# A change to a kernel

A Trainium2 kernel in Tile for eight cores. Each change is traced through the code before it is run; then its result is given, and at the end why.

## The inputs

From the reference program:

~~~python
D_MODEL = 1024
BATCH = 1
SEQ = 512
DEPTH = 1
GDN_HEADS = 8
GDN_HEAD_DIM = 64
GDN_WIDTH = GDN_HEADS * GDN_HEAD_DIM
GDN_CONV = 4
GDN_CHUNK = 64
RWKV_HEADS = 8
RWKV_HEAD_DIM = 64
RWKV_WIDTH = RWKV_HEADS * RWKV_HEAD_DIM
DECAY_LORA = 64
ICLR_LORA = 64
GATE_LORA = 160
RWKV_COLS = 3 * RWKV_WIDTH + DECAY_LORA + ICLR_LORA + GATE_LORA
IN_SIZES = (3 * GDN_WIDTH, GDN_WIDTH, GDN_HEADS, GDN_HEADS, RWKV_COLS, D_MODEL, D_MODEL)
D_IN = 3 * GDN_WIDTH + GDN_WIDTH + 2 * GDN_HEADS + RWKV_COLS + 2 * D_MODEL
D_FF = 2816
FFN_CONV = 3
NORM_EPS = 1e-6
LNX_EPS = 64e-5
kernel_name = "hybrid_gdn_rwkv7_convglu_adaln"
_first_inputs = setup_float32
_narrow_inputs = setup_float32
~~~

The reference program's inputs, by name, type and shape, before any split over the cores:

~~~text
x: bfloat16 [1, 512, 1024]
c: bfloat16 [1, 1024]
w_ada: bfloat16 [1, 1024, 6144]
b_ada: bfloat16 [1, 6144]
norm1_w: bfloat16 [1, 1024]
w_in: bfloat16 [1, 1024, 5936]
conv_gdn: bfloat16 [1, 4, 1536]
a_log: bfloat16 [1, 8]
dt_bias: bfloat16 [1, 8]
onorm_gdn: bfloat16 [1, 64]
w_branch_gdn: bfloat16 [1, 512, 1024]
mu_rwkv: bfloat16 [1, 1824]
w0: bfloat16 [1, 512]
w2: bfloat16 [1, 64, 512]
a0: bfloat16 [1, 512]
a2: bfloat16 [1, 64, 512]
g2: bfloat16 [1, 160, 512]
k_k: bfloat16 [1, 512]
k_a: bfloat16 [1, 512]
r_k: bfloat16 [1, 8, 64]
lnx_w: bfloat16 [1, 512]
lnx_b: bfloat16 [1, 512]
w_branch_rwkv: bfloat16 [1, 512, 1024]
w_out: bfloat16 [1, 1024, 1024]
norm2_w: bfloat16 [1, 1024]
w_ffn_in: bfloat16 [1, 1024, 5632]
conv_ffn: bfloat16 [1, 3, 2816]
w_ffn_out: bfloat16 [1, 2816, 1024]
norm_f_w: bfloat16 [1024]
~~~

## The kernel

This version passes the check below. Parts that the changes do not touch are left out, as marked.

~~~python
import math
import numpy as np
import ml_dtypes
import concourse.bass as bass
from concourse import mybir
BF = mybir.dt.bfloat16
F32 = mybir.dt.float32
U16 = mybir.dt.uint16
I32 = mybir.dt.int32
ACT = mybir.ActivationFunctionType
ALU = mybir.AluOpType
GROUPS = [list(range(8))]
CORES = ("core_a", "core_b", "hbm")
T = 512
D = 1024
NEG = -1.0e30
def input_shard_spec():
    return {
        "c": (None, CORES),
        "w_ada": (None, CORES, None),
        "k_k": (None, CORES),
        "k_a": (None, CORES),
        "r_k": (None, CORES, None),
        "lnx_w": (None, CORES),
        "lnx_b": (None, CORES),
        "conv_ffn": (None, None, CORES),
        "w_ffn_out": (None, CORES, None),
    }
def _constants():
    cols = {}
    parts = []
    at = [0]
    def add(name, m):
        a = np.zeros((128, m.shape[1]), np.float32)
        a[: m.shape[0]] = m
        cols[name] = (at[0], m.shape[1])
        at[0] += m.shape[1]
        parts.append(a)
    i = np.arange(128)
    s = np.arange(64)
    two = lambda m: np.concatenate([m, m], 0)
    add("ident", np.eye(128))
    pm = np.ones((128, 8))
    pm[:, 0] = 0.0
    add("first", pm)
    U = (s[:, None] <= s[None, :]).astype(np.float32)
# ... lines 47 to 55 left out
    for b in (1, 2, 4, 8, 16, 32):
# ... lines 57 to 59 left out
        add("mt%d" % b, two(-m.T))
    add("ph", ((i[:, None] % 64) == (i[None, :] % 64)) / 1024.0)
    return np.concatenate(parts, 1).astype(ml_dtypes.bfloat16), cols
def dump(nc, name, ap):
    return
def kernel(tc, ins, outs):
    nc = tc.nc
    ctab_np, ccols = _constants()
    ctab = nc.inline_tensor(ctab_np, name="ctab")
    NCC = ctab_np.shape[1]
    with tc.manual_schedule():
        _body(tc, nc, ins, outs, ctab, ccols, NCC)
def _body(tc, nc, ins, outs, ctab, ccols, NCC):
    mult, add, sub, mx = ALU.mult, ALU.add, ALU.subtract, ALU.max
    V, A, P, PE = nc.vector, nc.scalar, nc.gpsimd, nc.tensor
    with tc.sbuf_pool(name="sb", bufs=1) as sb, tc.psum_pool(name="ps", bufs=8) as pp:
        def st(shape, dt, name, tag=None):
            return sb.tile(shape, dt, name=name, tag=tag or name)
        def ps(name, dt=F32, cols=512):
            return pp.tile([128, cols], dt, name=name, tag="bank")
        nrs = [0]
        def rsqrt(x, scale, eps, p, n):
            nrs[0] += 1
            xe = st([p, n], F32, "rs_x%d" % nrs[0])
            y = st([p, n], F32, "rs_y%d" % nrs[0])
            t = st([p, n], F32, "rs_t%d" % nrs[0])
            V.tensor_scalar(xe[:], x, scale, eps, mult, add)
            V.tensor_scalar(y[:].bitcast(I32), xe[:].bitcast(I32), -0.5, float(0x5F3759DF), mult, add)
            for _ in range(2):
                V.tensor_tensor(t[:], y[:], y[:], mult)
                V.scalar_tensor_tensor(t[:], t[:], -0.5, xe[:], mult, mult)
                V.scalar_tensor_tensor(y[:], t[:], 1.5, y[:], add, mult)
            return y
        def mm(out, lhsT, rhs, start=True, stop=True):
            PE.matmul(out, lhsT, rhs, start=start, stop=stop, skip_group_check=True)
        wz = st([128, 512], BF, "wz", "G2")
        V.memset(wz[:], 0.0)
        cvec = st([128, 1], BF, "cvec")
        nc.sync.dma_start(out=cvec[:], in_=ins["c"][0, :].rearrange("(p o) -> p o", o=1))
        wada0 = st([128, 2048], BF, "wada0")
        nc.scalar.dma_start(out=wada0[:], in_=ins["w_ada"][0, :, 0:2048])
        NCA = ccols["U"][0]
        NCB = ccols["mt1"][0]
        cst = st([128, NCC], BF, "cst")
        nc.gpsimd.dma_start(out=cst[:, 0:NCA], in_=ctab[:, 0:NCA])
        pid = nc.sync.partition_id()
        xl = st([65, D], BF, "xl")
        nc.sync.dma_start(out=xl[1:65, :], in_=ins["x"][0, bass.ds(pid * 64, 64), :])
        nc.sync.dma_start(out=xl[0:1, :], in_=ins["x"][0, bass.ds((pid * 64 + 511) % 512, 1), :])
        def C(name, p0=0, p1=128):
            o, n = ccols[name]
            return cst[p0:p1, o : o + n]
        ident = C("ident")
        drow = st([67, 128], BF, "drow")
        V.memset(drow[64:67, :], 0.0)
# ... lines 115 to 121 left out
        w_in = ins["w_in"]
        def wload(dst, c0, n, dyn, eng=nc.sync):
            src = w_in[0, :, bass.ds(pid * dyn + c0, n)] if dyn else w_in[0, :, c0 : c0 + n]
            eng.dma_start(out=dst, in_=src.rearrange("(k p) c -> p k c", p=128))
        WL = st([128, 8, 384], BF, "WL")
        V.memset(WL[:, :, 288:384], 0.0)
# ... lines 128 to 145 left out
        th = st([128, 1], F32, "c_th")
        A.activation(th[:], cvec[:], ACT.Tanh, scale=0.5)
        cond = st([128, 1], BF, "cond")
        ones64 = st([128, 64], BF, "ones64")
# ... lines 150 to 172 left out
        def block(name, top, bot, n=128):
            t = st([128, n], BF, name)
            V.memset(t[:], 0.0)
            V.memset(t[0:64, 0:64], top)
            if bot:
                V.memset(t[64:128, 64:128], bot)
            return t
        bones = block("bones", 1.0, 1.0)
        bq = block("bq", 64.0, 0.0)
        bo64 = block("bo64", 1.0 / 64, 1.0 / 64)
        o1024 = st([128, 128], BF, "o1024")
        V.memset(o1024[:], 1.0 / 1024)
        raws = [st([128, T + 3], BF, "raw%d" % i) for i in range(3)]
        tts = [st([128, T], F32, "tt0"), st([128, T], F32, "tt1"), st([128, T], F32, "vt")]
        for i in range(3):
            V.memset(raws[i][:, 0:3], 0.0)
        RX = st([128, 8, 7, 64], BF, "RX")
        RXs = st([128, 8, 7, 64], BF, "RXs", "RXs")
        MS = st([128, 8, 4], F32, "MS")
        MSs = st([128, 8, 4], F32, "MSs")
        vr2 = st([4, 128], BF, "vr2")
        V.memset(vr2[:], 0.0)
        cfr = st([9, 128], BF, "cfr")
        V.memset(cfr[:], 0.0)
        mod_p = st([128, 48], F32, "mod_p")
        mod_g0 = st([128, 8, 16], F32, "mod_g0")
        mod_g1 = st([128, 8, 32], F32, "mod_g1")
        hT = [st([128, 2, 65], BF, "hT%d" % i) for i in range(4)]
        Hk = [st([128, 8, 2, 64], BF, "Hk%d" % i) for i in range(4)]
        gms = st([128, 8, 64], BF, "gms")
        G = st([128, 8, 64], BF, "G")
        gts = st([128, 8, 2, 64], BF, "gts")
        gtr = st([128, 8, 2, 64], BF, "gtr")
        Os = st([128, 8, 64], BF, "Os")
        Or = st([128, 8, 64], BF, "Or")
        h2s = st([128, 8, 64], BF, "h2s")
        fr = [st([128, 8, 64], BF, "fr%d" % j) for j in range(8)]
        ofs = st([128, 512], BF, "ofs")
        ofr = st([128, 8, 512], BF, "ofr")
        shared = [mod_g0, mod_g1, MS, gtr, Or, ofr] + Hk + fr
        with tc.collective(replica_groups=GROUPS, shared_outs=[t[:] for t in shared] + [RX[0:64, :, 1:3], RX[64:128, :, 2:7], G[64:128]], sems=30) as cc:
            nsem = [0]
            def send(dst, src, **kw):
                s = cc.sems[nsem[0]]
                nsem[0] += 1
                inc = cc.remote_dma_broadcast_einops(dst, src, remote_sem=s, **kw)
                cc.wait_inc(s, inc, acquire=[dst])
            def warm(n, cols=512):
                pwz = ps("pwz")
                for _ in range(n):
                    mm(pwz[:, 0:cols], wz[:, 0:128], wz[:, 0:cols])
            def sl(c):
                return slice(64 * c, 64 * c + 64)
            h3 = lambda t: t.rearrange("p (h t) -> p h t", h=8)
            c3 = lambda t: t[:].rearrange("p (c d) -> p c d", c=8)
            HV = [(0, 64), (64, 128)]
            warm(8)
            ss = st([65, 2], F32, "ss")
            junk = st([65, 2, 512], BF, "junk", "WU")
            A.activation(junk[:, 0, :], xl[:, 0:512], ACT.Square, accum_out=ss[:, 0:1])
            V.scalar_tensor_tensor(junk[:, 1, :], xl[:, 512:1024], 1.0, xl[:, 512:1024], mult, mult, accum_out=ss[:, 1:2])
            pm = ps("pm")
            for j in range(16):
                mm(pm[:, j : j + 1], wada0[:, 128 * j : 128 * j + 128], cond[:])
            warm(6)
            A.activation(mod_p[:, 0:16], pm[:, 0:16], ACT.Copy, scale=0.5)
            send(mod_g0[:], mod_p[:, 0:16], repeat="R p f -> S p R f")
            A.copy(WL[0:1, 0, 0:1], mod_p[0:1, 0:1])
            nc.scalar.dma_start(out=adt[:, 0, :], in_=ins["a_log"][:, :].to_broadcast([64, 8]))
            nc.scalar.dma_start(out=adt[:, 1, :], in_=ins["dt_bias"][:, :].to_broadcast([64, 8]))
            A.preload_act_table_set("natural_log_exp_and_others")
            wload(WL[:, :, 0:288], 2064 + 1536, 288, 0)
# ... lines 245 to 259 left out
            dr = st([65, 65], BF, "dr")
            V.tensor_scalar(dr[:], C("ident", 0, 65)[:, 0:65], rs[:], None, mult)
            pdr = ps("pdr", BF, 1024)
            PE.transpose(pdr[:, 0:67], drow[:], C("ident", 0, 67)[:, 0:67])
            dcol = st([128, 67], F32, "dcol")
            V.tensor_copy(dcol[:], pdr[:, 0:67])
            pt = [ps("pt%d" % i) for i in range(4)]
            for k in range(8):
                mm(pt[k // 2][:, 65 * (k % 2) : 65 * (k % 2) + 65], xl[:, 128 * k : 128 * k + 128], dr[:])
            warm(3)
            def modsum(dst, g, n, bias):
                V.tensor_reduce(dst, g[:].rearrange("p r f -> p f r"), mybir.AxisListType.X, add)
                V.tensor_tensor(dst, dst, bias, add)
            mod1 = st([128, 16], F32, "mod1")
            modsum(mod1[:], mod_g0, 16, dcol[:, 8:24])
# ... lines 275 to 299 left out
            for k in range(8):
                mm(pba[0:64, 0:16], hT[k // 2][:, k % 2, 1:65], Wba[:, k, :], start=(k == 0), stop=(k == 7))
            def lora(i0, i1):
                for k in range(8):
                    for i in range(i0, i1):
                        mm(plo[:, 65 * i : 65 * i + 65], WL[:, k, 128 * i : 128 * i + 128], hT[k // 2][:, k % 2, :], start=(k == 0 and i == 0), stop=(k == 7))
# ... lines 306 to 329 left out
            plo3 = plo[:, 0:195].rearrange("p (i t) -> p i t", i=3)
            def mix(i0, i1):
                n = i1 - i0
                V.tensor_tensor(lt[:, i0:i1], plo3[:, i0:i1, 0:64], dcol[:, 64 + i0 : 64 + i1].unsqueeze(2).to_broadcast([128, n, 64]), mult)
                V.tensor_tensor(lu[:, i0:i1], plo3[:, i0:i1, 1:65], mixw[:, i0:i1].unsqueeze(2).to_broadcast([128, n, 64]), mult)
                V.tensor_scalar(lt[:, i0:i1, 0], lt[:, i0:i1, 0], pmk[:], None, mult)
                V.tensor_tensor(lu[:, i0:i1], lu[:, i0:i1], lt[:, i0:i1], add)
            mix(0, 1)
            def sigm(dst, src, bias):
                A.activation(dst, src, ACT.Exp, scale=-1.0)
                A.activation(dst, dst, ACT.Ln, scale=2.0**-64, bias=tiny[0 : dst.shape[0]])
                A.activation(dst, dst, ACT.Exp, scale=-1.0, bias=bias)
            LR = st([128, 1, 64], BF, "LR")
            lth = st([128, 2, 64], F32, "lth")
            LRG = st([128, 2, 64], BF, "LRG")
# ... lines 345 to 369 left out
            def proj(p, W, n, k0, k1):
                for k in range(k0, k1):
                    mm(p[0:n, :].rearrange("p (r t) -> p r t", r=8), W[:, k, 0:n], Hk[k // 2][:, :, k % 2, :], start=(k == 0), stop=(k == 7))
            def conv4(raw, g, name):
                q = ps(name)
                for j in range(4):
                    mm(q[:], dg[:, 4 * g + j, :], raw[:, j : j + T], start=(j == 0), stop=(j == 3))
                return q
# ... lines 378 to 425 left out
            H = {}
            def owner_g2():
                pg = H["pg"] = ps("pg")
                for h in range(8):
                    mm(pg[64:128, sl(h)], g2a[:, sl(h)], LRG[:, 0, :], start=(h == 0), stop=False)
                    mm(pg[64:128, sl(h)], g2b[:, sl(h)], LRG[0:32, 1, :], start=False, stop=(h == 7))
            def owner_g3():
                A.copy(gms[64:128].rearrange("p h t -> p (h t)"), H["pg"][64:128, :])
                send(G[64:128], gms[64:128], rearrange="R p S f -> S p R f")
# ... lines 435 to 459 left out
            WG = st([128, 8, 256], BF, "WG")
# ... lines 461 to 463 left out
            WB = st([128, 8, D], BF, "WB")
            nc.sync.dma_start(out=WB[0:64], in_=ins["w_branch_gdn"][0, :, :].rearrange("(r p) c -> p r c", p=64))
            nc.sync.dma_start(out=WB[64:128], in_=ins["w_branch_rwkv"][0, :, :].rearrange("(r p) c -> p r c", p=64))
            WO = st([128, 8, D], BF, "WO")
            nc.sync.dma_start(out=WO[:], in_=ins["w_out"][0, :, :].rearrange("(k p) c -> p k c", p=128))
            WF = st([128, 8, 704], BF, "WF")
# ... lines 470 to 474 left out
            FT = [(0, 128), (128, 128), (256, 96)]
            WFO = st([128, 3, D], BF, "WFO", "RXs")
# ... lines 477 to 492 left out
            KN = st([128, T], BF, "KN")
            V.tensor_tensor(KN[:], sk[:], ri2[:], mult)
            ARQ = st([128, 3, T], BF, "ARQ")
            V.tensor_tensor(h3(ARQ[:, 0, :]), h3(KN[:]), RX[:, :, 3, :], mult)
            KB = st([128, T], BF, "KB")
# ... lines 498 to 502 left out
            LB = [[st([128, 4, 64], BF, "LB%d_%d" % (i, g)) for g in range(2)] for i in range(5)]
            LEV = (2, 4, 8, 16, 32)
# ... lines 505 to 509 left out
            RH = st([128, 8, 128], BF, "RH", "WL")
            VT = st([128, 8, 64], BF, "VT")
            KT = st([128, 8, 64], BF, "KT")
# ... lines 513 to 524 left out
            XT = []
# ... lines 526 to 535 left out
            for g in range(2):
                hc = slice(4 * g, 4 * g + 4)
                V.tensor_tensor(LA0[:, hc], pr0[g][:, 0:256].rearrange("p (c d) -> p c d", c=4), RX[:, hc, 1, :], mult)
                X = st([128, 4, 64], BF, "X%d" % g)
# ... lines 540 to 555 left out
            def pe_qnorm():
                H["pn1"] = ps("pn1")
                mm(H["pn1"][:], bq[0:64], sq1[0:64])
            def pe_v():
                H["vcv"] = conv4(raws[2], 2, "vcv")
            def pe_att():
                H["pr1"] = ps("pr1")
                for c in range(8):
                    mm(H["pr1"][0:64, sl(c)], KB[0:64, sl(c)], ARQ[0:64, 1, sl(c)])
                    mm(H["pr1"][64:128, sl(c)], KB[64:128, sl(c)], ARQ[64:128, 2, sl(c)])
            def pe_ak(i):
                p = H["pk%d" % i] = ps("pk%d" % i)
                for c in range(8):
                    mm(p[64:128, sl(c)], kt[64:128, sl(c)], ARQ[64:128, 2 * i, sl(c)])
            def pe_ta():
                ta_ = H["ta"] = ps("ta_")
                for c in range(8):
                    mm(ta_[0:64, sl(c)], KB[0:64, sl(c)], I64[0:64])
                    mm(ta_[64:128, sl(c)], ARQ[64:128, 0, sl(c)], I64[64:128])
            def pe_tk():
                tk = H["tk"] = ps("tk")
                for c in range(8):
                    mm(tk[0:64, sl(c)], KB[0:64, sl(c)], I64[0:64])
                    mm(tk[64:128, sl(c)], KB[64:128, sl(c)], dpc[64:128, c, :])
            def pe_tv():
                tv = H["tv"] = ps("tv")
                for c in range(8):
                    mm(tv[0:64, sl(c)], S3[0:64, sl(c)], C("cmat", 0, 64))
                    mm(tv[64:128, sl(c)], S3[64:128, sl(c)], C("cmat", 64, 128))
            def pe_tkd():
                tkd = H["tkd"] = ps("tkd")
                for c in range(8):
                    mm(tkd[64:128, sl(c)], kt[64:128, sl(c)], dpc[64:128, c, :])
            def pe_pav():
                H["pav"] = ps("pav")
                for c in range(8):
                    mm(H["pav"][64:128, sl(c)], AK0[64:128, c, :], VT[64:128, c, :])
            def pe_gate(i, k0, k1):
                if k0 == 0:
                    H["pgt%d" % i] = ps("pgt%d" % i)
                p = H["pgt%d" % i]
                for k in range(k0, k1):
                    mm(p[:].rearrange("p (r t) -> p r t", r=8), WG[:, k, 128 * i : 128 * i + 128], Hk[k // 2][:, :, k % 2, :], start=(k == 0), stop=(k == 7))
            def pe_bonus():
                H["pb"] = ps("pb")
                mm(H["pb"][64:128, :], rkm[64:128, :], rk2[64:128, :])
            def mod2_all():
                pm2 = ps("pm2")
                for j in range(32):
                    mm(pm2[:, j : j + 1], wada[:, 128 * j : 128 * j + 128], cond[:])
                V.tensor_scalar(mod_p[:, 16:48], pm2[:, 0:32], 0.5, None, mult)
                send(mod_g1[:], mod_p[:, 16:48], repeat="R p f -> S p R f")
            def act_qn():
                A.activation(ri1[:], H["pn1"][:], ACT.Ln, bias=cf[:, 2:3])
                A.activation(ri1[:], ri1[:], ACT.Exp, scale=-0.5)
            def pool_dpc():
                P.tensor_tensor(
                    dpc[64:128],
                    C("I64", 64, 128).unsqueeze(1).to_broadcast([64, 8, 64]),
                    MS[64:128, :, 3].unsqueeze(2).to_broadcast([64, 8, 64]),
                    mult,
                )
            def act_gate(i):
                A.activation(ge[i][:], H["pgt%d" % i][:], ACT.Exp, scale=-1.0)
                A.activation(ge[i][:], ge[i][:], ACT.Ln, scale=2.0**-64, bias=tiny[:])
                A.activation(gts[:, :, i, :], ge[i][:].rearrange("p (s t) -> p s t", s=8), ACT.Exp, scale=-1.0, bias=sb0[:])
            def inv_a(l, g):
                X, Xt = XT[g]
                py = ps("py")
                for i in range(4):
                    for p0, p1_ in HV:
                        mm(py[p0:p1_, sl(i)], LB[l][g][p0:p1_, i, :], X[p0:p1_, i, :])
                Yb = st([128, 4, 64], BF, "Yb%d_%d" % (g, l), "Yb%d" % g)
                A.copy(Yb[:].rearrange("p c d -> p (c d)"), py[:, 0:256])
                H["Yb%d" % g] = Yb
            def inv_b(l, g):
                X, Xt = XT[g]
                Yb = H["Yb%d" % g]
                flat = lambda t, p0, p1_: t[p0:p1_].rearrange("p c d -> p (c d)")
                pz2 = ps("pz2")
                pz1 = ps("pz1") if l < 4 else None
# ... lines 637 to 649 left out
                    for p0, p1_ in HV:
                        mm(pz2[p0:p1_, sl(i)], Yb[p0:p1_, i, :], Xt[p0:p1_, i, :], start=False)
                Xt2 = st([128, 4, 64], BF, "Xt%d_%d" % (g, l), "Xtn%d_%d" % (g, l % 2))
                V.tensor_copy(Xt2[:].rearrange("p c d -> p (c d)"), pz2[:, 0:256])
                XT[g] = (X2, Xt2)
            owner_g3()
            V.tensor_copy(raws[2][:, 3 : T + 3], p3[:])
            inv_a(0, 0)
            pool_dpc()
            inv_a(0, 1)
            V.tensor_tensor(S1[:], tts[1][:], qc[:], mult)
            P.tensor_tensor(sq1[0:64, :], S1[0:64, :], S1[0:64, :], mult)
            P.tensor_scalar(rkm[:], ones64[:], vc2[:, 2:3], 0.5, mult, mult)
            P.tensor_tensor(rk2[64:128, :], S1[64:128, :], kp[64:128, :], mult)
            P.tensor_scalar(cf[:, 7:8], vc2[:, 0:1], 0.5, None, mult)
            P.tensor_scalar(cf[:, 8:9], vc2[:, 1:2], 0.5, None, mult)
            P.memset(G2[0:64, :], 0.0)
            warm(1)
            inv_b(0, 0)
            inv_b(0, 1)
# ... lines 670 to 672 left out
            pe_ta()
            V.tensor_tensor(RH[:, :, 0:64], c3(H["ta"]), colb(1), mult)
            warm(1)
            inv_b(1, 0)
            inv_b(1, 1)
            sigm(tts[2][0:64, :], H["vcv"][0:64, :], sb0[0:64])
            pe_ak(0)
            V.tensor_tensor(AK0[64:128], c3(H["pk0"])[64:128], RX[64:128, :, 0, :], mult)
            p6 = ps("p6")
            proj(p6, W6, 64, 0, 2)
            inv_a(2, 0)
            inv_a(2, 1)
            V.tensor_tensor(S3[:], tts[2][:], H["vcv"][:], mult)
            proj(p6, W6, 64, 2, 4)
            inv_b(2, 0)
# ... lines 688 to 690 left out
            V.tensor_copy(VT[:].rearrange("p c d -> p (c d)"), H["tv"][:])
            V.tensor_tensor(Kd[:], c3(H["tk"]), colb(0), mult)
            pe_qnorm()
            inv_a(3, 0)
# ... lines 695 to 700 left out
            P.tensor_copy(RH[0:64, :, 64:128], VT[0:64])
            V.tensor_scalar(RH[64:128, :, 64:128], c3(H["pav"])[64:128], -1.0, None, mult)
            pe_tkd()
            proj(p6, W6, 64, 6, 8)
            inv_a(4, 0)
            inv_a(4, 1)
            pe_bonus()
            V.tensor_tensor(ARQ[:, 1, :], S1[:], ri1[:], mult)
            V.tensor_tensor(h3(ARQ[:, 2, :]), h3(ARQ[:, 1, :]), RX[:, :, 2, :], mult)
            warm(1)
            inv_b(4, 0)
            inv_b(4, 1)
# ... lines 713 to 715 left out
            WU = st([128, 8, 128], BF, "WU")
            for g in range(2):
                pw_ = ps("pw")
                for i in range(4):
                    c = 4 * g + i
                    for p0, p1 in HV:
                        mm(pw_[p0:p1, 128 * i : 128 * i + 128], XT[g][1][p0:p1, i, :], RH[p0:p1, c, :])
                dst = WU[:, 4 * g : 4 * g + 4, :].rearrange("p c d -> p (c d)")
                if g == 0:
                    A.copy(dst, pw_[:])
                else:
                    V.tensor_copy(dst, pw_[:])
            pe_att()
            pe_ak(1)
# ... lines 730 to 738 left out
            MT = st([128, 8, 64], BF, "MT")
            S = st([128, 8, 64], BF, "S")
            V.tensor_tensor(LA1[:], c3(H["pr1"]), RX[:, :, 1, :], mult)
            A.copy(MT[:, 1:4].rearrange("p c d -> p (c d)"), pmt[:, 64:256])
            V.tensor_copy(S[:, 1, :], pch[:, 0:64])
            A.copy(MT[:, 4:7].rearrange("p c d -> p (c d)"), pmt[:, 256:448])
            pe_gate(0, 0, 1)
            sigm(z1[:], p6[0:64, :], sb0[0:64])
            py = ps("pyo")
            def chain(c):
                for p0, p1 in HV:
                    mm(pch[p0:p1, sl(c)], MT[p0:p1, c, :], S[p0:p1, c, :], start=False)
                V.scalar_tensor_tensor(S[:, c + 1, :], S[:, c, :], MS[:, c, 3:4], pch[:, sl(c)], mult, add)
            def yintra(c):
                for p0, p1 in HV:
                    mm(py[p0:p1, sl(c)], WU[p0:p1, c, 64:128], LA1[p0:p1, c, :], start=(c == 0), stop=False)
                    if p0:
                        mm(py[p0:p1, sl(c)], VT[p0:p1, c, :], AK1[p0:p1, c, :], start=False, stop=False)
            def ystate(c):
                for p0, p1 in HV:
                    mm(py[p0:p1, sl(c)], S[p0:p1, c, :], QT[p0:p1, sl(c)], start=False)
            sqy = [st([128, 256], BF, "sqy%d" % h) for h in range(2)]
            riy = [st([128, 256], F32, "riy%d" % h) for h in range(2)]
            t1 = [st([128, 256], F32, "t1%d" % h) for h in range(2)]
            G1 = [st([128, 256], BF, "G1%d" % h) for h in range(2)]
            def ynorm1(h):
                hs = slice(256 * h, 256 * h + 256)
                A.activation(sqy[h][:], py[:, hs], ACT.Square)
                V.tensor_tensor(t1[h][:], py[:, hs], G1[h][:], mult)
                pms = ps("pms")
                mm(pms[:, 0:256], bo64[:], sqy[h][:])
                A.activation(riy[h][:], pms[:, 0:256], ACT.Ln, bias=cf[:, 3:4])
                A.activation(riy[h][:], riy[h][:], ACT.Exp, scale=-0.5)
            def ynorm2(h):
                hs = slice(256 * h, 256 * h + 256)
                V.tensor_tensor(t1[h][:], t1[h][:], riy[h][:], mult)
                V.tensor_tensor(Os[:].rearrange("p c t -> p (c t)")[:, hs], t1[h][:], G2[:, hs], add)
            pq = ps("pq")
            mm(pq[:], ident, ARQ[:, 2, :], start=True, stop=False)
            chain(1)
            V.tensor_tensor(AK1[64:128], c3(H["pk1"])[64:128], RX[64:128, :, 1, :], mult)
            for c in range(8):
                for p0, p1 in HV:
                    mm(pq[p0:p1, sl(c)], WU[p0:p1, c, 0:64], LA1[p0:p1, c, :], start=False, stop=(c == 7))
            QT = st([128, T], BF, "QT")
            chain(2)
            A.copy(QT[:], pq[:])
            yintra(0)
            yintra(1)
            pe_gate(0, 1, 2)
            V.tensor_tensor(bv[64:128, :], H["pb"][64:128, :], S3[64:128, :], mult)
            V.scalar_tensor_tensor(Gf[0:64, :], z1[:], 2.0, p6[0:64, :], mult, mult)
            chain(3)
            yintra(2)
            yintra(3)
            ystate(1)
            pe_gate(0, 2, 3)
            P.tensor_scalar(bv[64:128, :], bv[64:128, :], 0.5, cf[64:128, 8:9], mult, add)
            V.tensor_scalar(G1[0][:], Gf[:, 0:256], cf[:, 7:8], None, mult)
            chain(4)
            ystate(2)
            ystate(3)
            ynorm1(0)
            pe_gate(0, 3, 4)
            chain(5)
            V.tensor_scalar(G1[1][:], Gf[:, 256:512], cf[:, 7:8], None, mult)
            V.tensor_tensor(G2[64:128, :], bv[64:128, :], Gf[64:128, :], mult)
            yintra(4)
            yintra(5)
            pe_gate(0, 4, 5)
            chain(6)
            ynorm2(0)
            yintra(6)
            yintra(7)
            pe_gate(0, 5, 6)
            for c in range(4, 8):
                ystate(c)
            ynorm1(1)
            pe_gate(0, 6, 8)
            ynorm2(1)
            send(Or[:], Os[:], rearrange="R p S f -> S p R f")
            pe_gate(1, 0, 8)
            mod2_all()
            act_gate(0)
            act_gate(1)
            send(gtr[:], gts[:], rearrange="R p S i f -> S p R i f")
            mod2 = st([128, 32], F32, "mod2")
            xlT = st([128, 8, 64], BF, "xlT")
            for h in range(2):
                pxl = ps("pxl")
                for k in range(4):
                    mm(pxl[:, 64 * k : 64 * k + 64], xl[:, 512 * h + 128 * k : 512 * h + 128 * k + 128], C("ident", 0, 65)[:, 1:65])
                V.tensor_copy(xlT[:, 4 * h : 4 * h + 4].rearrange("p k t -> p (k t)"), pxl[:, 0:256])
            modsum(mod2[:], mod_g1, 32, dcol[:, 24:56])
            A2 = st([128, 8], F32, "A2")
            V.scalar_tensor_tensor(A2[:], mod2[:, 16:24], 1.0, dcol[:, 56:64], add, mult)
            g2c = st([128, 8], F32, "g2c")
            V.tensor_scalar(g2c[:], mod2[:, 24:32], 0.5, None, mult)
            pya = ps("pya")
            pyb = ps("pyb")
            for j in range(8):
                for r in range(8):
                    mm(pya[:, sl(j)], WB[0:64, r, 128 * j : 128 * j + 128], Or[0:64, r, :], start=(r == 0), stop=(r == 7))
                    mm(pyb[:, sl(j)], WB[64:128, r, 128 * j : 128 * j + 128], Or[64:128, r, :], start=(r == 0), stop=(r == 7))
            m1 = st([128, 8, 64], F32, "mm1", "bv")
            m2 = st([128, 8, 64], F32, "mm2", "ri1")
            mT = st([128, 8, 64], BF, "mT")
            for h in range(2):
                hk = slice(4 * h, 4 * h + 4)
                V.tensor_tensor(m1[:, hk], gtr[:, hk, 0, :], c3(pya)[:, hk], mult)
                V.tensor_tensor(m2[:, hk], gtr[:, hk, 1, :], c3(pyb)[:, hk], mult)
                V.tensor_tensor(mT[:, hk], m1[:, hk], m2[:, hk], add)
            x2 = st([128, 8, 64], F32, "x2", "tt1")
            z2 = st([128, 8, 64], F32, "z2", "ri2")
            sqx = st([128, 8, 64], BF, "sqx", "tt0")
            pn = ps("pn")
            for h in range(2):
                po = ps("po")
                for jj in range(4):
                    j = 4 * h + jj
                    for k in range(8):
                        mm(po[:, sl(jj)], WO[:, k, 128 * j : 128 * j + 128], mT[:, k, :], start=(k == 0), stop=(k == 7))
                hk = slice(4 * h, 4 * h + 4)
                V.tensor_tensor(x2[:, hk], po[:, 0:256].rearrange("p (k t) -> p k t", k=4), mod2[:, hk].unsqueeze(2).to_broadcast([128, 4, 64]), mult)
                V.tensor_tensor(x2[:, hk], x2[:, hk], xlT[:, hk], add)
                A.activation(sqx[:, hk], x2[:, hk], ACT.Square)
                V.tensor_tensor(z2[:, hk], x2[:, hk], A2[:, hk].unsqueeze(2).to_broadcast([128, 4, 64]), mult)
            for k in range(8):
                mm(pn[:, 0:64], o1024[:], sqx[:, k, :], start=(k == 0), stop=(k == 7))
            rix = st([128, 64], F32, "rix")
            A.activation(rix[:], pn[:, 0:64], ACT.Ln, bias=epsc[:])
            A.activation(rix[:], rix[:], ACT.Exp, scale=-0.5)
            A.preload_act_table_set("exp_and_others")
            for i in range(4):
                k2 = slice(2 * i, 2 * i + 2)
                V.tensor_tensor(z2[:, k2], z2[:, k2], rix[:].unsqueeze(1).to_broadcast([128, 2, 64]), mult)
                V.tensor_tensor(h2s[:, k2], z2[:, k2], mod2[:, 8 + 2 * i : 10 + 2 * i].unsqueeze(2).to_broadcast([128, 2, 64]), add)
                send(Hk[i][:], h2s[:, k2], repeat="R p k f -> S p R k f")
            xhi = st([128, 8, 64], BF, "xhi", "lw")
            V.tensor_copy(xhi[:], x2[:])
            xlo = st([128, 8, 64], BF, "xlo", "rk2")
            V.tensor_tensor(xlo[:], x2[:], xhi[:], sub)
            pcf = ps("pcf", BF, 1024)
            PE.transpose(pcf[:, 0:9], cfr[:], C("ident", 0, 9)[:, 0:9])
            cfc = st([128, 9], F32, "cfc")
            V.tensor_copy(cfc[:], pcf[:, 0:9])
            def ffin(c0, n, name):
                p = ps(name)
                for k in range(8):
                    mm(p[0:n, :].rearrange("p (r t) -> p r t", r=8), WF[:, k, c0 : c0 + n], Hk[k // 2][:, :, k % 2, :], start=(k == 0), stop=(k == 7))
                return p
            us, gxs, sgs = [], [], []
            pgs = [ffin(o, n, "pgx") for o, n in FT]
            pus = [ffin(352 + o, n, "pux") for o, n in FT]
            for i, (o, n) in enumerate(FT):
                gx = st([128, T], F32, "gx%d" % i, ["ta", "vt", "bv"][i])
                A.activation(gx[0:n, :], pgs[i][0:n, :], ACT.Copy, scale=cfc[0:n, 3 * i + 2 : 3 * i + 3])
                gxs.append(gx)
            for i, (o, n) in enumerate(FT):
                gx = gxs[i]
                for d in (1, 2):
                    V.scalar_tensor_tensor(
                        gx[0:n, d:T], pgs[i][0:n, 0 : T - d], cfc[0:n, 3 * i + 2 - d : 3 * i + 3 - d], gx[0:n, d:T], mult, add
                    )
                tg = st([128, T], BF, "tg%d" % i, ["sq1", "sq2", "uk"][i])
                A.activation(tg[0:n, :], gx[0:n, :], ACT.Tanh, scale=0.5)
                sg = st([128, T], BF, "sg%d" % i, ["S2", "S1", "S3"][i])
                V.scalar_tensor_tensor(sg[0:n, :], tg[0:n, :], 1.0, gx[0:n, :], add, mult)
                sgs.append(sg)
            A.preload_act_table_set("natural_log_exp_and_others")
            for i, (o, n) in enumerate(FT):
                u = st([128, T], BF, "u%d" % i, ["KB", "kp", "kt"][i])
                V.tensor_tensor(u[0:n, :], sgs[i][0:n, :], pus[i][0:n, :], mult)
                us.append(u)
            fosb = st([128, 8, 8, 64], BF, "fosb", "Wall")
            fos = [fosb[:, j] for j in range(8)]
            order = [0, 4, 1, 5, 2, 6, 3, 7]
            for n_, j in enumerate(order):
                pf = ps("pf")
                for i, (o, n) in enumerate(FT):
                    mm(pf[:], WFO[0:n, i, 128 * j : 128 * j + 128], us[i][0:n, :], start=(i == 0), stop=(i == 2))
                dst = fos[j].rearrange("p s t -> p (s t)")
                if n_ % 2 == 0:
                    A.activation(dst, pf[:], ACT.Copy, scale=g2c[:, j : j + 1])
                else:
                    V.tensor_scalar(dst, pf[:], g2c[:, j : j + 1], None, mult)
                send(fr[j][:], fos[j], rearrange="R p S f -> S p R f")
            pout = ps("pout")
            for j in order:
                h, q = j // 4, j % 4
                o = pout[64 * h : 64 * h + 64, 128 * q : 128 * q + 128]
                mm(o, xhi[:, j, :], ident, start=True, stop=False)
                mm(o, xlo[:, j, :], ident, start=False, stop=False)
                for r in range(8):
                    mm(o, fr[j][:, r, :], ident, start=False, stop=(r == 7))
            sqf = st([128, 512], BF, "sqf", "tt0")
            ssf = st([128, 1], F32, "ssf")
            A.activation(sqf[:], pout[:], ACT.Square, accum_out=ssf[:])
            phf = st([128, 128], F32, "phf")
            V.tensor_copy(phf[:], C("ph"))
            pfn = ps("pfn")
            mm(pfn[:, 0:1], phf[:], ssf[:])
            rf = st([128, 1], F32, "rf")
            A.activation(rf[:], pfn[:, 0:1], ACT.Ln, bias=epsc[:])
            A.activation(rf[:], rf[:], ACT.Exp, scale=-0.5)
            V.scalar_tensor_tensor(ofs[:], pout[:], rf[:], wfb[:], mult, mult)
            for q in range(4):
                send(ofr[32 * q : 32 * q + 32], ofs[32 * q : 32 * q + 32], repeat="R p f -> S p R f")
        out = outs[0]
        for q in range(4):
            h, tt = q // 2, 32 * (q % 2)
            eng = nc.sync if q % 2 == 0 else nc.scalar
            eng.dma_start(
                out=out[0, :, 512 * h : 512 * h + 512].rearrange("(r t) f -> t r f", r=8)[tt : tt + 32],
                in_=ofr[32 * q : 32 * q + 32],
            )
~~~

## The check

Each version is built for the chip and then run in the instruction-level simulator with its race detector on. The run must end, and the outputs must be finite and agree with the reference within bounds. A version can fail by a data race, a semaphore race, a deadlock, NaN or inf, wrong values, a read of memory that it has not written, or a refusal by the build. The simulator fills memory that was never written with NaN and refuses most reads of bytes that still belong to an earlier tile. Tile gives a tile its slot at its first write; tiles of one tag take their slots in the order in which the code first writes them, while other ready work may be reordered; a deadlock over slots is found when the kernel is built.

## Change 1, to the kernel above

~~~diff
--- before.py
+++ after.py
@@ -92,7 +92,7 @@
             return y
         def mm(out, lhsT, rhs, start=True, stop=True):
             PE.matmul(out, lhsT, rhs, start=start, stop=stop, skip_group_check=True)
-        wz = st([128, 512], BF, "wz", "G2")
+        wz = st([128, 512], BF, "wz")
         V.memset(wz[:], 0.0)
         cvec = st([128, 1], BF, "cvec")
         nc.sync.dma_start(out=cvec[:], in_=ins["c"][0, :].rearrange("(p o) -> p o", o=1))
@@ -205,7 +205,8 @@
         gtr = st([128, 8, 2, 64], BF, "gtr")
         Os = st([128, 8, 64], BF, "Os")
         Or = st([128, 8, 64], BF, "Or")
-        h2s = st([128, 8, 64], BF, "h2s")
+        h2s = [st([128, 2, 64], BF, "h2s%d" % i) for i in range(4)]
+        phf = st([128, 128], F32, "phf")
         fr = [st([128, 8, 64], BF, "fr%d" % j) for j in range(8)]
         ofs = st([128, 512], BF, "ofs")
         ofr = st([128, 8, 512], BF, "ofr")
@@ -656,6 +657,7 @@
             V.tensor_copy(raws[2][:, 3 : T + 3], p3[:])
             inv_a(0, 0)
             pool_dpc()
+            P.tensor_copy(phf[:], C("ph"))
             inv_a(0, 1)
             V.tensor_tensor(S1[:], tts[1][:], qc[:], mult)
             P.tensor_tensor(sq1[0:64, :], S1[0:64, :], S1[0:64, :], mult)
@@ -786,143 +788,190 @@
             yintra(0)
             yintra(1)
             pe_gate(0, 1, 2)
+            pe_gate(0, 2, 3)
             V.tensor_tensor(bv[64:128, :], H["pb"][64:128, :], S3[64:128, :], mult)
             V.scalar_tensor_tensor(Gf[0:64, :], z1[:], 2.0, p6[0:64, :], mult, mult)
             chain(3)
             yintra(2)
             yintra(3)
             ystate(1)
-            pe_gate(0, 2, 3)
+            pe_gate(0, 3, 4)
+            pe_gate(0, 4, 5)
             P.tensor_scalar(bv[64:128, :], bv[64:128, :], 0.5, cf[64:128, 8:9], mult, add)
             V.tensor_scalar(G1[0][:], Gf[:, 0:256], cf[:, 7:8], None, mult)
             chain(4)
             ystate(2)
             ystate(3)
             ynorm1(0)
-            pe_gate(0, 3, 4)
+            pe_gate(0, 5, 6)
+            pe_gate(0, 6, 7)
             chain(5)
             V.tensor_scalar(G1[1][:], Gf[:, 256:512], cf[:, 7:8], None, mult)
             V.tensor_tensor(G2[64:128, :], bv[64:128, :], Gf[64:128, :], mult)
             yintra(4)
             yintra(5)
-            pe_gate(0, 4, 5)
+            pe_gate(0, 7, 8)
+            pe_gate(1, 0, 1)
             chain(6)
             ynorm2(0)
             yintra(6)
             yintra(7)
-            pe_gate(0, 5, 6)
+            pe_gate(1, 1, 2)
+            pe_gate(1, 2, 3)
             for c in range(4, 8):
                 ystate(c)
             ynorm1(1)
-            pe_gate(0, 6, 8)
+            pe_gate(1, 3, 4)
+            pe_gate(1, 4, 5)
+            pe_gate(1, 5, 6)
+            pe_gate(1, 6, 7)
+            pe_gate(1, 7, 8)
             ynorm2(1)
             send(Or[:], Os[:], rearrange="R p S f -> S p R f")
-            pe_gate(1, 0, 8)
+            pxl = [ps("pxl0"), ps("pxl1")]
+            for k in range(8):
+                mm(pxl[k // 4][:, 64 * (k % 4) : 64 * (k % 4) + 64], xl[:, 128 * k : 128 * k + 128], C("ident", 0, 65)[:, 1:65])
             mod2_all()
             act_gate(0)
             act_gate(1)
             send(gtr[:], gts[:], rearrange="R p S i f -> S p R i f")
+            xlT = [st([128, 4, 64], BF, "xlT%d" % h) for h in range(2)]
+            for h in range(2):
+                V.tensor_copy(xlT[h][:].rearrange("p k t -> p (k t)"), pxl[h][:, 0:256])
+            pcf = ps("pcf", BF, 1024)
+            PE.transpose(pcf[:, 0:9], cfr[:], C("ident", 0, 9)[:, 0:9])
+            cfc = st([128, 9], F32, "cfc")
+            V.tensor_copy(cfc[:], pcf[:, 0:9])
             mod2 = st([128, 32], F32, "mod2")
-            xlT = st([128, 8, 64], BF, "xlT")
-            for h in range(2):
-                pxl = ps("pxl")
-                for k in range(4):
-                    mm(pxl[:, 64 * k : 64 * k + 64], xl[:, 512 * h + 128 * k : 512 * h + 128 * k + 128], C("ident", 0, 65)[:, 1:65])
-                V.tensor_copy(xlT[:, 4 * h : 4 * h + 4].rearrange("p k t -> p (k t)"), pxl[:, 0:256])
             modsum(mod2[:], mod_g1, 32, dcol[:, 24:56])
             A2 = st([128, 8], F32, "A2")
             V.scalar_tensor_tensor(A2[:], mod2[:, 16:24], 1.0, dcol[:, 56:64], add, mult)
             g2c = st([128, 8], F32, "g2c")
             V.tensor_scalar(g2c[:], mod2[:, 24:32], 0.5, None, mult)
-            pya = ps("pya")
-            pyb = ps("pyb")
-            for j in range(8):
-                for r in range(8):
-                    mm(pya[:, sl(j)], WB[0:64, r, 128 * j : 128 * j + 128], Or[0:64, r, :], start=(r == 0), stop=(r == 7))
-                    mm(pyb[:, sl(j)], WB[64:128, r, 128 * j : 128 * j + 128], Or[64:128, r, :], start=(r == 0), stop=(r == 7))
-            m1 = st([128, 8, 64], F32, "mm1", "bv")
-            m2 = st([128, 8, 64], F32, "mm2", "ri1")
-            mT = st([128, 8, 64], BF, "mT")
+            q4 = lambda t: t[:, 0:256].rearrange("p (k t) -> p k t", k=4)
+            mT = [st([128, 4, 64], BF, "mT%d" % h) for h in range(2)]
+            m1 = [st([128, 4, 64], F32, "mm1%d" % h, "t1%d" % h) for h in range(2)]
+            m2 = [st([128, 4, 64], F32, "mm2%d" % h, "riy%d" % h) for h in range(2)]
             for h in range(2):
                 hk = slice(4 * h, 4 * h + 4)
-                V.tensor_tensor(m1[:, hk], gtr[:, hk, 0, :], c3(pya)[:, hk], mult)
-                V.tensor_tensor(m2[:, hk], gtr[:, hk, 1, :], c3(pyb)[:, hk], mult)
-                V.tensor_tensor(mT[:, hk], m1[:, hk], m2[:, hk], add)
-            x2 = st([128, 8, 64], F32, "x2", "tt1")
-            z2 = st([128, 8, 64], F32, "z2", "ri2")
-            sqx = st([128, 8, 64], BF, "sqx", "tt0")
-            pn = ps("pn")
-            for h in range(2):
-                po = ps("po")
+                pya, pyb = ps("pya%d" % h), ps("pyb%d" % h)
                 for jj in range(4):
                     j = 4 * h + jj
-                    for k in range(8):
-                        mm(po[:, sl(jj)], WO[:, k, 128 * j : 128 * j + 128], mT[:, k, :], start=(k == 0), stop=(k == 7))
+                    for r in range(8):
+                        mm(pya[:, sl(jj)], WB[0:64, r, 128 * j : 128 * j + 128], Or[0:64, r, :], start=(jj == 0 and r == 0), stop=(r == 7))
+                        mm(pyb[:, sl(jj)], WB[64:128, r, 128 * j : 128 * j + 128], Or[64:128, r, :], start=(jj == 0 and r == 0), stop=(r == 7))
+                V.tensor_tensor(m1[h][:], gtr[:, hk, 0, :], q4(pya), mult)
+                V.tensor_tensor(m2[h][:], gtr[:, hk, 1, :], q4(pyb), mult)
+                V.tensor_tensor(mT[h][:], m1[h][:], m2[h][:], add)
+            x2 = [st([128, 4, 64], F32, "x2%d" % h, ["z1", "ri1"][h]) for h in range(2)]
+            z2 = [st([128, 4, 64], F32, "z2%d" % h, ["tt0", "vt"][h]) for h in range(2)]
+            sqx = [st([128, 4, 64], BF, "sqx%d" % h, "sqy%d" % h) for h in range(2)]
+            pn = ps("pn")
+            po = [ps("po0"), ps("po1")]
+            for kh in range(2):
+                for j in range(8):
+                    for kk in range(4):
+                        k = 4 * kh + kk
+                        mm(po[j // 4][:, sl(j % 4)], WO[:, k, 128 * j : 128 * j + 128], mT[kh][:, kk, :], start=(j % 4 == 0 and k == 0), stop=(k == 7))
+                if kh == 0:
+                    warm(2)
+            for h in range(2):
                 hk = slice(4 * h, 4 * h + 4)
-                V.tensor_tensor(x2[:, hk], po[:, 0:256].rearrange("p (k t) -> p k t", k=4), mod2[:, hk].unsqueeze(2).to_broadcast([128, 4, 64]), mult)
-                V.tensor_tensor(x2[:, hk], x2[:, hk], xlT[:, hk], add)
-                A.activation(sqx[:, hk], x2[:, hk], ACT.Square)
-                V.tensor_tensor(z2[:, hk], x2[:, hk], A2[:, hk].unsqueeze(2).to_broadcast([128, 4, 64]), mult)
+                V.tensor_tensor(x2[h][:], q4(po[h]), mod2[:, hk].unsqueeze(2).to_broadcast([128, 4, 64]), mult)
+                V.tensor_tensor(x2[h][:], x2[h][:], xlT[h][:], add)
+                A.activation(sqx[h][:], x2[h][:], ACT.Square)
+            for h in range(2):
+                hk = slice(4 * h, 4 * h + 4)
+                V.tensor_tensor(z2[h][:], x2[h][:], A2[:, hk].unsqueeze(2).to_broadcast([128, 4, 64]), mult)
             for k in range(8):
-                mm(pn[:, 0:64], o1024[:], sqx[:, k, :], start=(k == 0), stop=(k == 7))
+                mm(pn[:, 0:64], o1024[:], sqx[k // 4][:, k % 4, :], start=(k == 0), stop=(k == 7))
+            warm(8)
             rix = st([128, 64], F32, "rix")
             A.activation(rix[:], pn[:, 0:64], ACT.Ln, bias=epsc[:])
             A.activation(rix[:], rix[:], ACT.Exp, scale=-0.5)
             A.preload_act_table_set("exp_and_others")
             for i in range(4):
-                k2 = slice(2 * i, 2 * i + 2)
-                V.tensor_tensor(z2[:, k2], z2[:, k2], rix[:].unsqueeze(1).to_broadcast([128, 2, 64]), mult)
-                V.tensor_tensor(h2s[:, k2], z2[:, k2], mod2[:, 8 + 2 * i : 10 + 2 * i].unsqueeze(2).to_broadcast([128, 2, 64]), add)
-                send(Hk[i][:], h2s[:, k2], repeat="R p k f -> S p R k f")
+                k2 = slice(2 * (i % 2), 2 * (i % 2) + 2)
+                zz2 = z2[i // 2]
+                V.tensor_tensor(zz2[:, k2], zz2[:, k2], rix[:].unsqueeze(1).to_broadcast([128, 2, 64]), mult)
+                V.tensor_tensor(h2s[i][:], zz2[:, k2], mod2[:, 8 + 2 * i : 10 + 2 * i].unsqueeze(2).to_broadcast([128, 2, 64]), add)
+                send(Hk[i][:], h2s[i][:], repeat="R p k f -> S p R k f")
             xhi = st([128, 8, 64], BF, "xhi", "lw")
-            V.tensor_copy(xhi[:], x2[:])
             xlo = st([128, 8, 64], BF, "xlo", "rk2")
-            V.tensor_tensor(xlo[:], x2[:], xhi[:], sub)
-            pcf = ps("pcf", BF, 1024)
-            PE.transpose(pcf[:, 0:9], cfr[:], C("ident", 0, 9)[:, 0:9])
-            cfc = st([128, 9], F32, "cfc")
-            V.tensor_copy(cfc[:], pcf[:, 0:9])
-            def ffin(c0, n, name):
-                p = ps(name)
+            for h in range(2):
+                hk = slice(4 * h, 4 * h + 4)
+                P.tensor_copy(xhi[:, hk], x2[h][:])
+                P.tensor_tensor(xlo[:, hk], x2[h][:], xhi[:, hk], sub)
+            def ffmm(p, c0, n, k):
+                mm(p[0:n, :].rearrange("p (r t) -> p r t", r=8), WF[:, k, c0 : c0 + n], Hk[k // 2][:, :, k % 2, :], start=(k == 0), stop=(k == 7))
+            pgs = [ps("pg%d" % i) for i in range(3)]
+            pus = [ps("pu%d" % i) for i in range(3)]
+            for k in range(8):
+                for i in range(2):
+                    ffmm(pgs[i], FT[i][0], FT[i][1], k)
+            for k in range(8):
+                ffmm(pgs[2], FT[2][0], FT[2][1], k)
+            for i, (o, n) in enumerate(FT):
                 for k in range(8):
-                    mm(p[0:n, :].rearrange("p (r t) -> p r t", r=8), WF[:, k, c0 : c0 + n], Hk[k // 2][:, :, k % 2, :], start=(k == 0), stop=(k == 7))
-                return p
-            us, gxs, sgs = [], [], []
-            pgs = [ffin(o, n, "pgx") for o, n in FT]
-            pus = [ffin(352 + o, n, "pux") for o, n in FT]
-            for i, (o, n) in enumerate(FT):
-                gx = st([128, T], F32, "gx%d" % i, ["ta", "vt", "bv"][i])
-                A.activation(gx[0:n, :], pgs[i][0:n, :], ACT.Copy, scale=cfc[0:n, 3 * i + 2 : 3 * i + 3])
-                gxs.append(gx)
-            for i, (o, n) in enumerate(FT):
-                gx = gxs[i]
+                    ffmm(pus[i], 352 + o, n, k)
+            gxs = [st([128, T], F32, "gx%d" % i, ["tt1", "ge0", "bv"][i]) for i in range(3)]
+            tgs = [st([128, T], BF, "tg%d" % i, ["sq1", "sq2", "uk"][i]) for i in range(3)]
+            sgs = [st([128, T], BF, "sg%d" % i, ["S2", "S1", "S3"][i]) for i in range(3)]
+            us = [st([128, T], BF, "u%d" % i, ["KB", "kp", "kt"][i]) for i in range(3)]
+            def f_gx(i):
+                o, n = FT[i]
+                A.activation(gxs[i][0:n, :], pgs[i][0:n, :], ACT.Copy, scale=cfc[0:n, 3 * i + 2 : 3 * i + 3])
                 for d in (1, 2):
                     V.scalar_tensor_tensor(
-                        gx[0:n, d:T], pgs[i][0:n, 0 : T - d], cfc[0:n, 3 * i + 2 - d : 3 * i + 3 - d], gx[0:n, d:T], mult, add
+                        gxs[i][0:n, d:T], pgs[i][0:n, 0 : T - d], cfc[0:n, 3 * i + 2 - d : 3 * i + 3 - d], gxs[i][0:n, d:T], mult, add
                     )
-                tg = st([128, T], BF, "tg%d" % i, ["sq1", "sq2", "uk"][i])
-                A.activation(tg[0:n, :], gx[0:n, :], ACT.Tanh, scale=0.5)
-                sg = st([128, T], BF, "sg%d" % i, ["S2", "S1", "S3"][i])
-                V.scalar_tensor_tensor(sg[0:n, :], tg[0:n, :], 1.0, gx[0:n, :], add, mult)
-                sgs.append(sg)
+            def f_tg(i):
+                n = FT[i][1]
+                A.activation(tgs[i][0:n, :], gxs[i][0:n, :], ACT.Tanh, scale=0.5)
+            def f_sg(i):
+                n = FT[i][1]
+                V.scalar_tensor_tensor(sgs[i][0:n, :], tgs[i][0:n, :], 1.0, gxs[i][0:n, :], add, mult)
+            def f_u(i):
+                n = FT[i][1]
+                V.tensor_tensor(us[i][0:n, :], sgs[i][0:n, :], pus[i][0:n, :], mult)
+            f_gx(0)
+            f_gx(1)
+            f_tg(0)
+            f_tg(1)
+            f_sg(0)
+            f_u(0)
+            f_gx(2)
+            f_sg(1)
+            f_u(1)
+            f_tg(2)
             A.preload_act_table_set("natural_log_exp_and_others")
-            for i, (o, n) in enumerate(FT):
-                u = st([128, T], BF, "u%d" % i, ["KB", "kp", "kt"][i])
-                V.tensor_tensor(u[0:n, :], sgs[i][0:n, :], pus[i][0:n, :], mult)
-                us.append(u)
+            f_sg(2)
+            f_u(2)
             fosb = st([128, 8, 8, 64], BF, "fosb", "Wall")
             fos = [fosb[:, j] for j in range(8)]
             order = [0, 4, 1, 5, 2, 6, 3, 7]
-            for n_, j in enumerate(order):
-                pf = ps("pf")
-                for i, (o, n) in enumerate(FT):
-                    mm(pf[:], WFO[0:n, i, 128 * j : 128 * j + 128], us[i][0:n, :], start=(i == 0), stop=(i == 2))
+            pfs = {}
+            def f_out(j, i0, i1):
+                if i0 == 0:
+                    pfs[j] = ps("pf%d" % j)
+                for i in range(i0, i1):
+                    n = FT[i][1]
+                    mm(pfs[j][:], WFO[0:n, i, 128 * j : 128 * j + 128], us[i][0:n, :], start=(i == 0), stop=(i == 2))
+            def f_send(n_, j):
                 dst = fos[j].rearrange("p s t -> p (s t)")
                 if n_ % 2 == 0:
-                    A.activation(dst, pf[:], ACT.Copy, scale=g2c[:, j : j + 1])
+                    A.activation(dst, pfs[j][:], ACT.Copy, scale=g2c[:, j : j + 1])
                 else:
-                    V.tensor_scalar(dst, pf[:], g2c[:, j : j + 1], None, mult)
+                    V.tensor_scalar(dst, pfs[j][:], g2c[:, j : j + 1], None, mult)
                 send(fr[j][:], fos[j], rearrange="R p S f -> S p R f")
+            for j in order[0:4]:
+                f_out(j, 0, 2)
+            for n_, j in enumerate(order[0:4]):
+                f_out(j, 2, 3)
+                f_send(n_, j)
+            for n_, j in enumerate(order[4:8]):
+                f_out(j, 0, 3)
+                f_send(n_, j)
             pout = ps("pout")
             for j in order:
                 h, q = j // 4, j % 4
@@ -934,14 +983,15 @@
             sqf = st([128, 512], BF, "sqf", "tt0")
             ssf = st([128, 1], F32, "ssf")
             A.activation(sqf[:], pout[:], ACT.Square, accum_out=ssf[:])
-            phf = st([128, 128], F32, "phf")
-            V.tensor_copy(phf[:], C("ph"))
+            pw2 = st([128, 512], F32, "pw2", "tt1")
+            V.tensor_tensor(pw2[:], pout[:], wfb[:], mult)
             pfn = ps("pfn")
             mm(pfn[:, 0:1], phf[:], ssf[:])
             rf = st([128, 1], F32, "rf")
             A.activation(rf[:], pfn[:, 0:1], ACT.Ln, bias=epsc[:])
             A.activation(rf[:], rf[:], ACT.Exp, scale=-0.5)
-            V.scalar_tensor_tensor(ofs[:], pout[:], rf[:], wfb[:], mult, mult)
+            A.activation(ofs[:, 0:256], pw2[:, 0:256], ACT.Copy, scale=rf[:])
+            V.tensor_scalar(ofs[:, 256:512], pw2[:, 256:512], rf[:], None, mult)
             for q in range(4):
                 send(ofr[32 * q : 32 * q + 32], ofs[32 * q : 32 * q + 32], repeat="R p f -> S p R f")
         out = outs[0]
~~~

### Trace

1. Hunks in order.
 a. `wz` leaves tag "G2" for its own tag.
 b. `h2s` becomes four [128,2,64] tiles. `phf` is declared early.
 c. `P.tensor_copy(phf[:], C("ph"))` joins the Pool queue.
 d. `pe_gate` steps are redistributed, so pgt1 opens before `chain(6)`.
 e. The `pxl` matmuls and the `cfr` transpose move up. `xlT` becomes two tiles.
 f. `pya/pyb`, `m1/m2`, `mT`, `x2`, `z2` and `sqx` are split per half, on tags t1h, riyh, z1/ri1, tt0/vt and sqyh. Start flags change. The `WO` loop runs over kh on the outside.
 g. `warm(2)` and `warm(8)` are added. `xhi/xlo` go to Pool.
 h. The FFN becomes staged helpers. gx tags become tt1, ge0, bv.
 i. The output matmuls of four banks are opened before their evacuations.
 j. The tail adds `pw2` on tt1, and `ofs` is written by two engines.

2. `wz`: the late `warm` calls read wz[:, 0:512], written by `V.memset(wz[:], 0.0)`. Under the old tag, a warm after G2's first write would read a lost slot. With its own tag nothing replaces it. The cost is 512*2 = 1024 bytes per partition. h2s stays 4*256 = 1024 bytes, and phf, xlT and mT keep their totals. Other tiles use tags already present, except that the tag "ge0" is not confirmed by a printed line. The total cannot be formed.

3. Do the gate steps cover every k exactly once? pgt0: 0-1, 1-2, 2-3, 3-4, 4-5, 5-6, 6-7, 7-8. pgt1: 0-1, 1-2, 2-3, then 3-4 through 7-8. Each has start only at k=0 and stop at k=7. The interleaved groups in pch, pyo, pgt0 and pgt1 are separate "bank" tiles, so no `first_mm` clears another's bits.

4. Is there a bank for pgt1? At `pe_gate(1, 0, 1)`, pch, pgt0 and pyo are live, with pms possibly live too. pb is freed by the `bv` product, p6 by `Gf`, and pq by `A.copy(QT[:], pq[:])`. All of those come earlier and none depends on pgt1. Five of eight banks are used. Next come pms(1), pxl0, pxl1 and pm2. pyo and pch end with ynorm1(1) and chain(6). Live at most: pgt0, pgt1, pxl0, pxl1, pm2, then pcf. The first V instruction to need PE here is pm2's evacuation, which PE reaches without needing pxl freed. No cycle.

5. Could a peer's second send into Hk land while this core's gates still read it? The peer's `send(Hk[i][:], h2s[i][:]...)` follows rix, which needs all of sqx, hence x2, po, mT and `m1[h]`, which reads `gtr`. gtr holds data from every core. Each core sends it only after `act_gate(1)`, which reads pgt1 after its k=7 matmul. The skill page on TensorE states that matmuls start and complete in program order, so pgt0 and the earlier p6 reads are finished too. The order closes at the gtr exchange. The number of send calls is unchanged: one each for Or, gtr, mod_g1, then four Hk, eight fr and four ofr, so the 30 semaphores serve as before.

6. Start flags for pya. jj=0, r=0 starts and clears the bank over four quadrants, since M is 128. At jj=1, r=0, start is False on columns 64:128, whose bits are clear, so it overwrites; r=1..7 add. jj=3 is the same on 192:256. The Trainium skill on PSUM says exactly this: one `first_mm` in the bank, later groups on disjoint columns overwrite. pyb is another tile and bank, so the row tiles 0:64 and 64:128 do not share one.

7. `po`: kh=0, j=0, k=0 starts po0; j=4, k=0 starts po1. j=1, k=0 finds clear bits and overwrites. At kh=1, j=0, k=4 the bit is set and it adds to columns 0:64; j=7, k=7 ends. No start occurs in kh=1, so the partial sums survive. `warm(2)` writes a separate pwz bank. Live banks before it: pya0, pyb0, pya1, pyb1, po0, po1, at most six, then pwz and pn: eight. The pya0/pyb0 readers need only PE work already issued. No deadlock.

8. Tag successions. m1[h] follows t1[h], last read in `ynorm2(h)`. m2[h] follows riy[h], read there as well. sqx[h] follows sqy[h], read by the pms matmul. x2[0] follows z1, last read in `Gf`. x2[1] follows ri1, last read making ARQ[:, 1]. z2[0] and z2[1] follow tts[0] and tts[2], the latter read for S3. Each earlier reader stands above the new first write. z1's declared shape is not printed, but tags size slots to the largest tile and reserve all partitions, so a 64-partition predecessor does no harm.

9. Indices for h2s: i=0 takes z2[0][:, 0:2], i=1 z2[0][:, 2:4], i=2 z2[1][:, 0:2], i=3 z2[1][:, 2:4]. mod2 columns 8+2i run 8, 10, 12, 14. They match the old columns. xlT[h] holds k=4h..4h+3, as `pxl[k // 4]` with 64*(k % 4) gives.

10. Pool operands: `P.tensor_copy(xhi[:, hk], x2[h][:])` and the subtract use SBUF tiles only, legal for Pool. The subtract reads xhi on the same partitions, the same Q7 core, and its dependency is tracked. x2's bytes are not given to gx0 now (tt1, not z1/ri1), so Pool's late read meets no overwriter. pout needs xhi and xlo, both written on all eight k. phf is written on Pool long before `pfn`, and the fp32 copy of bf16 1/1024 is exact.

11. FFN: ffmm for pgs[0] and pgs[1] alternates at each k, each with start at k=0 in its own bank; pgs[2] and the three pus follow. Six banks. gx0 on tt1 follows tts[1], read for S1. gx1 on ge0 would follow `act_gate(0)`. gx2 on bv follows the G2 product. f_gx precedes f_tg, f_tg precedes f_sg, and f_sg precedes f_u for every i. Both V taps precede the tanh. All three tanh calls come before the table preload.

12. Output banks: f_out(0,0,2), (4), (1), (5) open four. Two banks are free beside the six; the others come from pgs0 and pgs1, whose readers in f_gx do not need pf. f_out(j,2,3) needs us[2], which needs pus2, already issued. The other four pf tiles can take the banks of pgs2 and the three pus, whose readers do not need pf either. Eight j, each with i=0,1,2. `fos[j]`, `g2c` and `fr[j]` keep index j. No cycle.

13. Tail: pw2 on tt1 follows gx0, last read in f_sg(0). ACT Square and the V product both read the pout bank. Unordered, the Trainium skill on PSUM makes that a collision, but the same-bank dependency tracking between engines serializes them. ofs[:, 0:256] comes from ACT and 256:512 from V, together all 512 columns; each send reads both halves and depends on both. The product pout*wfb*rf is the same.

14. PE transpose of cfr: nine bf16 columns, an odd count, zeroes the half-word after column 8 in pcf; only 0:9 is read. cfc is written before f_gx.

15. Weighing. No step ends in a failure. The riskiest new access is the split accumulation in po across kh, closed by `start=(j % 4 == 0 and k == 0)`. Next is the Hk overwrite, closed by the gtr dependency. What remains open is space and the unseen ge0 declaration. The forecast is a pass.

Verdict before the run: it passes the check (chance of passing: 86 in 100).

### Result

The version passed the check.

## Why change 1 passed

A near version deadlocked:

~~~text
concourse.bass_interp.DeadlockException: Deadlock detected!
Tile G2_624 (needed by I-747, InstMemset from kernel.py::668) is waiting for a slot of tag 'G2' (without tag= or offset=, a tile's tag is its name) of pool 'sb' (bufs=1); all of that tag's slots are held by wz_102.
If the tiles on a line above must be live at the same time, raise bufs= for their tag or give some of them another tag.
Core 0, ins I-1119, InstTensorCopy from kernel.py::703 deadlocked waiting for instruction I-747, InstMemset from kernel.py::668 to start in instruction I-1119
[cut]
~~~

From that version to this one:

~~~diff
--- before.py
+++ after.py
@@ -93,5 +93,5 @@
         def mm(out, lhsT, rhs, start=True, stop=True):
             PE.matmul(out, lhsT, rhs, start=start, stop=stop, skip_group_check=True)
-        wz = st([128, 512], BF, "wz", "G2")
+        wz = st([128, 512], BF, "wz")
         V.memset(wz[:], 0.0)
         cvec = st([128, 1], BF, "cvec")
@@ -864,6 +864,6 @@
                 V.tensor_tensor(m2[h][:], gtr[:, hk, 1, :], q4(pyb), mult)
                 V.tensor_tensor(mT[h][:], m1[h][:], m2[h][:], add)
-            x2 = [st([128, 4, 64], F32, "x2%d" % h) for h in range(2)]
-            z2 = [st([128, 4, 64], F32, "z2%d" % h) for h in range(2)]
+            x2 = [st([128, 4, 64], F32, "x2%d" % h, ["z1", "ri1"][h]) for h in range(2)]
+            z2 = [st([128, 4, 64], F32, "z2%d" % h, ["tt0", "vt"][h]) for h in range(2)]
             sqx = [st([128, 4, 64], BF, "sqx%d" % h, "sqy%d" % h) for h in range(2)]
             pn = ps("pn")
@@ -915,5 +915,5 @@
                 for k in range(8):
                     ffmm(pus[i], 352 + o, n, k)
-            gxs = [st([128, T], F32, "gx%d" % i, ["tt1", "vt", "bv"][i]) for i in range(3)]
+            gxs = [st([128, T], F32, "gx%d" % i, ["tt1", "ge0", "bv"][i]) for i in range(3)]
             tgs = [st([128, T], BF, "tg%d" % i, ["sq1", "sq2", "uk"][i]) for i in range(3)]
             sgs = [st([128, T], BF, "sg%d" % i, ["S2", "S1", "S3"][i]) for i in range(3)]
~~~

The easiest place to break was the slot of `wz`. The change adds `warm(2)` and `warm(8)` late on TensorE, and both read `wz`. Keeping `wz` live that long is safe because of `wz = st([128, 512], BF, "wz")`: no other tile waits for its slot.

The near version kept the tag "G2" with bufs=1. Its message says that `G2_624`, needed by memset I-747, waits for the slot held by `wz_102`, and that I-1119, an InstTensorCopy, waits for I-747. By the code I-747 is `P.memset(G2[0:64, :], 0.0)`, and I-1119 is likely `P.tensor_copy(RH[0:64, :, 64:128], VT[0:64])` behind it on Pool.

The rest of the cycle comes from the code. The `pw` matmuls need RH, and `ynorm2` needs G2 to make `Os`. The late warms stand behind that work in TensorE's order, yet `wz` is released only after them. The rule, from the message and the task's slot statement, is that a one-slot tag passes on only after its old tile's last use.

The earlier passing kernel shared the tag too. Its last printed warm stood before `inv_b(4, 0)`, ahead of every read of G2 and of the `pw` matmuls, so `wz` could be released.

On a chip. No chip run of this version is shown, and a pass in the simulator leaves that open.

The trace in hindsight. Step 2 decided it: it found that `wz` on its own tag is replaced by nothing. Its mechanism is false: "a warm after G2's first write would read a lost slot". G2's first write cannot get the slot before the last warm, and in the near version work ahead of that warm on TensorE needs that write, so the outcome is a deadlock. The earlier kernel itself wrote `warm(1)` just after the G2 memset and passed. Step 15 ranked the `po` accumulation as riskiest and left out `wz`, the risk that the near run shows.

The "ge0" tag in steps 2 and 11 rested on left-out lines, as did the "z1" tag in step 8. Step 2 excepted only "ge0" from the tags already present, though no printed line declares "z1" either. The pass settles that both serve and that space suffices in the build.

To carry over. When a change adds late uses of a tile that shares a bufs=1 tag, check whether any instruction ahead of those uses depends on the tag's next tile, directly or through an instruction queued behind that tile's first write.
